# A change to a kernel

A Trainium2 kernel in raw Bass. Each change is traced through the code before it is run; then its result is given, and at the end why.

## The inputs

From the reference program:

~~~python
D_MODEL = 1024
BATCH = 1
SEQ = 512
DEPTH = 2
DEC_BATCH = 1
DEC_SEQ = 32
PAST_LEN = 256
CHUNK = 64
Q_BLOCK = 128
EPS = 1e-6
H_A = 8
A_NOPE = 64
A_ROPE = 32
A_V = 64
Q_LORA = 384
KV_LORA = 256
ROPE_THETA = 10000.0
H_B = 8
D_B = 64
H_C = 8
D_C = 64
H_IDX = 8
D_IDX = 64
TOPK_MAX = 256
NUM_BUCKETS = 32
MAX_DISTANCE = 256
N_BRANCH = 3
MIX_W = 512
D_FF = 2816
IN_SPLITS = (Q_LORA, KV_LORA, A_ROPE,
             H_B * D_B, H_B * D_B, H_B * D_B,
             H_C * D_C, D_C, D_C, H_IDX * D_IDX, D_IDX, H_IDX,
             D_MODEL, D_MODEL, D_MODEL)
IN_OFFSETS = tuple(int(o) for o in np.cumsum(IN_SPLITS)[:-1])
N_IN = int(sum(IN_SPLITS))
kernel_name = 'hybrid_mla_stickbreak_dsa_stream'
_drawn_inputs = setup_inputs
def setup_inputs(seed: int = 0) -> dict:
    key = jax.random.key(seed)
    ks = jax.random.split(key, 24)
    def nrm(k, shape, scale):
        return jax.random.normal(k, shape, jnp.float32) * scale
    def gain(k, shape):
        return 1.0 + 0.02 * jax.random.normal(k, shape, jnp.float32)
    return {
        'x_prompt': nrm(ks[0], (BATCH, SEQ, D_MODEL), 1.0),
        'x_sample': nrm(ks[1], (DEC_BATCH, DEC_SEQ, D_MODEL), 1.0),
        'cache_mla_ckv': nrm(ks[2], (DEPTH, DEC_BATCH, PAST_LEN, KV_LORA), 1.0),
        'cache_mla_krope': nrm(ks[3], (DEPTH, DEC_BATCH, PAST_LEN, A_ROPE), 1.0),
        'cache_sb_k': nrm(ks[4], (DEPTH, DEC_BATCH, PAST_LEN, H_B, D_B), 1.0),
        'cache_sb_v': nrm(ks[5], (DEPTH, DEC_BATCH, PAST_LEN, H_B, D_B), 1.0),
        'cache_dsa_k': nrm(ks[6], (DEPTH, DEC_BATCH, PAST_LEN, D_C), 1.0),
        'cache_dsa_v': nrm(ks[7], (DEPTH, DEC_BATCH, PAST_LEN, D_C), 1.0),
        'cache_dsa_kidx': nrm(ks[8], (DEPTH, DEC_BATCH, PAST_LEN, D_IDX), 1.0),
        'rel_bias': nrm(ks[9], (NUM_BUCKETS, H_C), 0.3),
        'ffn_pre_gain': gain(ks[10], (DEPTH, 2, D_MODEL)),
        'w_ffn_up': nrm(ks[11], (DEPTH, 2, D_MODEL, 2 * D_FF), D_MODEL ** -0.5),
        'w_ffn_down': nrm(ks[12], (DEPTH, 2, D_FF, D_MODEL), D_FF ** -0.5),
        'ffn_post_gain': gain(ks[13], (DEPTH, 2, D_MODEL)),
        'mix_pre_gain': gain(ks[14], (DEPTH, D_MODEL)),
        'w_in': nrm(ks[15], (DEPTH, D_MODEL, N_IN), D_MODEL ** -0.5),
        'mla_q_norm': gain(ks[16], (DEPTH, Q_LORA)),
        'w_mla_uq': nrm(ks[17], (DEPTH, Q_LORA, H_A * (A_NOPE + A_ROPE)), Q_LORA ** -0.5),
        'mla_kv_norm': gain(ks[18], (DEPTH, KV_LORA)),
        'w_mla_ukv': nrm(ks[19], (DEPTH, KV_LORA, H_A * (A_NOPE + A_V)), KV_LORA ** -0.5),
        'w_branch': nrm(ks[20], (DEPTH, N_BRANCH, MIX_W, D_MODEL), MIX_W ** -0.5),
        'w_o': nrm(ks[21], (DEPTH, D_MODEL, D_MODEL), D_MODEL ** -0.5),
        'mix_post_gain': gain(ks[22], (DEPTH, D_MODEL)),
    }
def setup_inputs(seed=0):
    import zlib
    import numpy as np
    out = dict(_drawn_inputs(seed))
    spreads = {}
    factors = {'mla_q_norm': 6.367, 'mla_kv_norm': 2.973}
    for name, (base, spread) in spreads.items():
        noise = np.random.default_rng([zlib.crc32(name.encode()), seed]).standard_normal(out[name].shape)
        drawn = base * np.exp(spread * noise) if base else spread * noise
        out[name] = __import__('jax').numpy.asarray(drawn.astype(out[name].dtype))
    for name, factor in factors.items():
        out[name] = (out[name] * factor).astype(out[name].dtype)
    return out
~~~

## The kernel

This version passes the check below. Parts that the changes do not touch are left out, as marked.

~~~python
import math
from contextlib import ExitStack
import numpy as np
import concourse.bass as bass
from concourse import mybir
F32 = mybir.dt.float32
F32R = mybir.dt.float32r
BF16 = mybir.dt.bfloat16
ALU = mybir.AluOpType
ACT = mybir.ActivationFunctionType
AX_X = mybir.AxisListType.X
P = 128
DEPTH, D, D_FF = 2, 1024, 2816
SEQ, NEW, PAST = 512, 32, 256
TOK = SEQ + NEW
HALF = TOK // 2
# ... lines 17 to 20 left out
H, DH, ROPE = 8, 64, 32
Q_LORA, KV_LORA = 384, 256
MIX = H * DH
KD, KF = D // P, D_FF // P
# ... lines 25 to 30 left out
SCALE_A = (64 + 32) ** -0.5
# ... lines 32 to 36 left out
NSLOT = 4
# ... lines 38 to 41 left out
CH_A, CH_M, CH_B = 0, CH_FFN, CH_FFN + CH_MIX
PC_FFN = 2 * KF + 2 * KD
PC_MIX = 30 + 48 + 8
PC_A, PC_M, PC_B = 0, PC_FFN, PC_FFN + PC_MIX
PC_LAYER = 2 * PC_FFN + PC_MIX
PIECE = 1408
T_FFN = (2 * KF + KD) // 2
T_MIX = 26
T_LAYER = 2 * T_FFN + T_MIX
T_A, T_M, T_B = 0, T_FFN, T_FFN + T_MIX
NORMS = {"pre_a": (0, 0, 8), "post_a": (1, 8, 8), "mix": (2, 16, 8), "q": (3, 24, 3), "kv": (4, 27, 2),
# ... lines 53 to 58 stand in the diff
N_HP = 4
N_BP = N_HP * NBLK
N_BU = N_BP + 3
MASK_AT = [0, 128, 384, 768, 1280]
MASK_W = [128, 256, 384, 512, W_S]
ACC_AT = {1: 1024, 2: 1280, 4: 1664, 3: 2176}
def mixer_tiles():
# ... lines 66 to 74 left out
FILL = [(n, a, b) for n, spans in enumerate(FILLS) for a, b in spans]
TILES = mixer_tiles()
assert len(TILES) == 2 * T_MIX
TILE = {name: i for i, name in enumerate(TILES)}
MIX_CHUNKS = ([("w_in", i, 2048, TILES[2 * i + 1]) for i in range(3)]
# ... lines 80 to 82 left out
              + [("w_mg", 3 * n + b, 1536, m) for m, (b, n) in enumerate(MERGES)]
# ... lines 84 to 89 left out
PIECE_OF = {t: i for i, t in enumerate(TILES[:7])} | {t: 11 + i for i, t in enumerate(TILES[9:28])} | {f"wo{n}": 78 + n for n in range(KD)}
VA_KEYS = [(0, 1), (2, 3), (4, 5), (6,)]
def build(nc, d):
    with ExitStack() as ctx:
# ... lines 94 to 97 left out
        PS = ctx.enter_context(nc.psum_tensor("PS", [P, 8, 512], F32))
        xT = sb("xT", [P, KD, TOK])
# ... lines 100 to 108 left out
        sq = sb("sq", [P, 2, TOK])
        rstd = sb("rstd", [P, TOK])
        eps_c = sb("eps_c", [P, 1])
# ... lines 112 to 115 left out
        sums = sb("sums", [P, 2, 2])
        rinv = sb("rinv", [P, 2, 4])
        ARENA = 35400
        arena_at = nc.sbuf_base
        arena = sb("arena", [P, ARENA])
        ones, neg_ones, neg_tri, ident, sb_mask, chunk_mask = (cst[:, i, :] for i in range(6))
        def region_r(name, at, *shape):
            return nc.alloc_sbuf_tensor_at(name, [P, *shape], F32R, offset=arena_at + 4 * at)
        def region(at, *shape):
            n = int(np.prod(shape))
            v = arena[:, at:at + n]
            if len(shape) == 2:
                v = v.rearrange("p (a b) -> p a b", a=shape[0])
            return v
        act_h = region_r("act_h", 0, KF, TOK)
        act_l = region_r("act_l", KF * TOK, KF, TOK)
        y_f = region(2 * KF * TOK, KD, TOK)
        u_l = region_r("u_l", 2 * KF * TOK, KD, TOK)
        piece_h = region_r("piece_h", (ARENA - 2 * PIECE) // 8 * 8, 2, PIECE)
        gate_s = sq
        piece_m = region_r("piece_m", ARENA - 2048, 2, 1024)
        u_norm_m = region(23448, KD, TOK)
        u_lm = region_r("u_lm", 23448, KD, TOK)
        VB = region(0, 7, 512)
        VC = region(3584, 7, DH)
        kC = region(4032, NKEY)
        qC = region(4832, 4, TOK)
        qB = region(7008, 4, TOK)
        kB = region(9184, 4, NKEY)
        kr = region(12384, NKEY)
        msk = arena[:, 13536:13536 + 784].bitcast(BF16)
        ckv = region(14320, KKV, NKEY)
        qI = region(15920, 4, SEQ + P)
        ql = region(15920, KQ, TOK)
        rope_t = region(17552, TOK)
        kI = region(18480, NKEY)
        wI = region(19280, 5, H)
        x_flat = xT[:].rearrange("p a b -> p (a b)")
        rel = x_flat[:, 0:1024].rearrange("p (a b) -> p a b", a=2)
        rstd_kv = xT[:, 0, :]
        acc = x_flat
        topw, eqv, cum = (x_flat[:, 2688 + 512 * i:3200 + 512 * i] for i in range(3))
        vw_f = region(22296, SEQ + P)
        kr_raw = region(22296, 2, TOK)
        sb_s = region(17552, 2, 1664)
        sb_a = region(20880, 2, 1280)
        sb_s3 = region(28952, 2, 512)
        sb_e = [sq[:, :, 0:512], region(27928, 2, 512)]
        VA = region(0, 7, 512)
        kA = region(9184, 4, NKEY)
        qAr = region(20184, 2, TOK)
        qAn = region(21272, 4, TOK)
        probs = [region(14320, 2, 512), region(30280, 2, 512), region(31304, 2, 512)]
        probT = [region(15344, 2, 512), region(16368, 2, 512)]
        T5 = region(17552, 4, 512)
        T5s = region(19600, 2, W_S)
        topw_tab = region(28288, NREL)
        onehot = region(NREL, NREL)
        relb = region(2 * NREL, H)
        ident_b, sb_mask_b, chunk_mask_b = (
            nc.alloc_sbuf_tensor_at(name, [P, P], BF16, offset=arena_at + 4 * at)
            for name, at in (("ident_b", 13184), ("sb_mask_b", 13312), ("chunk_mask_b", 27800)))
        o_l = [region_r(f"o_l{b}", at, 4, TOK) for b, at in enumerate((21272, 7008, 4832))]
        o_h = [region_r(f"o_h{b}", at, 4, TOK) for b, at in enumerate((11360, 27928, 13536))]
# ... lines 180 to 190 stand in the diff
            "merge_ready", "merge_step", "gate_done", "gate_out", "br_done", "br_out", "x_saved", "x_back", "init_ready", "tab_ps", "tab_sb", "u_norm", "u_high",
            "w_high", "w_low", "half_read", "gate_step", "v_step", "split", "split_c", "vw_turned", "rows_ki", "silu_done", "ropes_in", "masks_ready")}
        done = [sem("tile_done0"), sem("tile_done1")]
        vacated = [sem("tile_vacated0"), sem("tile_vacated1")]
        loaded = [sem(f"slot_loaded{i}") for i in range(NSLOT)]
        blk = ctx.enter_context(nc.Block())
        def alone(eng):
            eng.nop(nofuse=True)
        def unit(u):
            return PS[:, 2 * u:2 * u + 2, :]
        def g_of(l, c):
            return gain[:, l, c:c + 1]
# ... lines 203 to 236 left out
        def _(sp):
            sp.dma_start(xT[:], d["x"]).then_inc(S["x_in"], 16)
# ... lines 239 to 250 left out
            def ffn(l, ab, t0, c0, after):
                w0 = ab * KF
                with sp.Fori(0, 4) as i:
                    for j in range(4):
                        consumed(l, 1, t0 + i * 4 + j)
                        load(one("w_up", l, w0 + i * 4 + j + 4), 2048, c0 + j)
                for f in range(16, KF - 4):
                    consumed(l, 1, t0 + f)
                    load(one("w_up", l, w0 + f + 4), 2048, c0 + f)
# ... lines 260 to 272 left out
            def mixer(l):
                sp.wait_ge(S["xnew"], l * 24 + 16)
                sp.dma_start(d["xs"], xT[:]).then_inc(S["x_saved"], 16)
                for k in range(CH_MIX):
# ... lines 277 to 279 left out
                    else:
                        sp.wait_ge(S["br_done"], l * N_MERGE + by + 1)
                        alone(sp)
                        if by == N_MERGE - 1:
                            sp.wait_ge(S["merge_ready"], l * KD + KD)
                            alone(sp)
                            sp.dma_start(xT[:], d["xs"]).then_inc(S["x_back"], 16)
# ... lines 287 to 296 left out
            sp.dma_start(d["y"], xT[:]).then_inc(S["y_out"], 16)
            sp.wait_ge(S["y_out"], 16)
# ... lines 299 to 302 left out
        def _(pool):
# ... lines 304 to 321 left out
            for l in range(DEPTH):
# ... lines 323 to 328 left out
                def cached(dst, name):
                    pool.dma_start(dst, d[name][bass.ds(l, 1)].rearrange(
                        "l p a b -> p (l a) b" if len(dst.shape) == 3 else "l p a b -> p (l a b)")).then_inc(S["cache_in"], 16)
# ... lines 332 to 364 left out
                pool.dma_start(d["o_kr"][bass.ds(l, 1)].rearrange("l p b -> p (l b)")[:, 0:SEQ], kr[0:ROPE, 0:SEQ]).then_inc(S["rows_out"], 16)
                pool.dma_start(d["o_kr"][bass.ds(l, 1)].rearrange("l p b -> p (l b)")[:, SEQ:TOK], kr[0:ROPE, KEY_NEW:NKEY]).then_inc(S["rows_out"], 16)
# ... lines 367 to 389 left out
                alone(pool)
# ... lines 391 to 401 left out
                for m in range(KD, 2 * KD):
# ... lines 403 to 405 left out
                    if m - KD in (1, 3):
                        h0 = 4 + (m - KD - 1)
                        pool.wait_ge(S["bias_ready"], step_of(l, 1, 4 * ((h0 - 4) // 2) + 3) + 1)
                        alone(pool)
                        for h in (h0, h0 + 1):
# ... lines 411 to 414 left out
                for n, (ch, at, m) in enumerate(OUT_PIECES):
                    low(l, PC_M, 78 + n, (CH_M + ch, n % 2), at, m)
                ffn(l, PC_B, CH_B)
            pool.wait_ge(S["rows_out"], 16 * 12 * DEPTH)
            pool.wait_ge(S["rows_ki"], 16 * 2 * DEPTH)
        @blk.tensor
        def _(pe):
            mm = nc.tensor.matmul
            pe.sem_inc(vacated[0], 2)
            pe.sem_inc(vacated[1], 2)
            pe.sem_inc(S["sq_used"], 2)
            pe.sem_inc(S["root"], 1)
            for n in ("idx_rel", "idx_acc", "probs_ready", "pt_done", "pt_copied", "pv_done", "branch_out"):
# ... lines 428 to 433 left out
            for c in range(2):
                last = mm(PS[0:H, c, 0:320], relb[0:32, :], onehot[0:32, 320 * c:320 * c + 320], start=True, stop=True)
            last.then_inc(S["tab_ps"], 1)
# ... lines 437 to 441 left out
            def open_tile(l, u, turn):
                pe.wait_ge(vacated[u], l * T_LAYER + turn + 2)
            def product(u, steps, n=(0, HALF, TOK), first=True, last=True, m=P):
                ins = None
                for s, (w, x) in enumerate(steps):
                    for b in range(2):
                        ins = mm(PS[0:m, 2 * u + b, 0:n[b + 1] - n[b]], w, x[:, n[b]:n[b + 1]],
# ... lines 449 to 454 stand in the diff
                    pe.wait_ge(S["root"], l * N_NORM + j + 1)
# ... lines 456 to 461 stand in the diff
                ins.then_inc(S["sq_used"], 1)
            def sum_partitions(l, norm):
# ... lines 464 to 475 stand in the diff
                for k in range(K):
                    w = buf[:, hs, k * P:(k + 1) * P]
                    for n, x in enumerate((x_h, x_l)):
                        for b in range(2):
                            mm(PS[:, 2 * u + b, 0:HALF], w, x[k][:, HALF * b:HALF * b + HALF],
                               start=first and k == 0 and n == 0, stop=False)
                pe.wait_ge(S["w_low"], piece + 1)
                for k in range(K):
                    for b in range(2):
# ... lines 485 to 491 stand in the diff
                            before(k)
                        pe.wait_ge(S["hready"], l * 24 + h0 + k + 1)
                        for g in range(2):
                            if k == 0:
                                pe.wait_ge(S["w_high"], piece + g + 1)
                            for n, x in enumerate((x_h, x_l)):
# ... lines 498 to 503 stand in the diff
                            if q == 0:
                                pe.wait_ge(S["w_low"], piece + g + 1)
                            for b in range(2):
                                ins = mm(PS[:, 2 * g + b, 0:HALF], w_l[g][:, q * P:(q + 1) * P], x_h[q][:, HALF * b:HALF * b + HALF],
                                         start=False, stop=q == KD - 1)
                            if q == KD - 1:
                                ins.then_inc(done[g], 1)
            def ffn(l, t0, c0, p0, pre, post, h0):
                u_h, u_lo = [uT_r[:, k, 0:TOK] for k in range(KD)], [u_l[:, k, :] for k in range(KD)]
                def up(f, ch):
                    for g in range(2):
                        open_tile(l, g, t0 + f)
                        split_product(l, g, l * PC_LAYER + p0 + f * 2 + g, g, ring_r[:, ch % NSLOT, g * 1024:g * 1024 + 1024],
                                      u_h, u_lo, buf=piece_h)
# ... lines 518 to 524 stand in the diff
                        up(i * 4 + j + 1, c0 + j + 1)
                up(KF - 1, c0 + KF - 1)
                pe.wait_ge(vacated[1], l * T_LAYER + t0 + 11 + 2)
                def down(u, turn, n, ch):
                    open_tile(l, u, turn)
                    for kh in range(2):
                        if kh and u == 0:
                            pe.wait_ge(vacated[1], l * T_LAYER + t0 + KF + 2)
                        split_product(l, u, l * PC_LAYER + p0 + 2 * KF + n * 2 + kh, kh, ring_r[:, (ch + kh) % NSLOT, :],
                                      [act_h[:, 11 * kh + k, :] for k in range(11)], [act_l[:, 11 * kh + k, :] for k in range(11)],
                                      first=kh == 0, last=kh == 1, buf=piece_h)
                alone(pe)
                with pe.Fori(0, 2) as i:
                    for j in range(4):
                        down(j % 2, t0 + KF + j // 2 + i * 2, i * 4 + j, c0 + KF + 2 * j)
                sum_partitions(l, post)
# ... lines 541 to 546 stand in the diff
                    t = TILE[name]
                    open_tile(l, t % 2, T_M + t // 2)
                    product(t % 2, steps, **kw)
                def split_tile(name, x_h, x_l, chunk_of, at):
                    t, piece = TILE[name], PIECE_OF[name]
                    open_tile(l, t % 2, T_M + t // 2)
                    split_product(l, t % 2, l * PC_LAYER + PC_M + piece, piece % 2, ring_r[:, (ch + chunk_of) % NSLOT, at:at + 1024],
                                  x_h, x_l)
                for g in range(2):
                    open_tile(l, g, T_M)
                first_pair(l, l * PC_LAYER + PC_M, [ring_r[:, ch % NSLOT, g * 1024:g * 1024 + 1024] for g in range(2)], u_h, u_lo, 8,
# ... lines 558 to 567 left out
                for i in range(4):
                    piece = 7 + i
                    slot, at, _ = IN_PIECES[piece]
                    w_h, w_l = piece_m[:, piece % 2, :], ring_r[:, (ch + slot) % NSLOT, at:at + 1024]
                    pe.wait_ge(S["w_low"], l * PC_LAYER + PC_M + piece + 1)
                    for s in range(5):
                        for kk in range(2):
                            k, n = 2 * i + kk, slice(512 * kk, 512 * kk + 512)
                            for m, (x, w) in enumerate(((uT_r, w_h), (u_lm, w_h), (uT_r, w_l))):
                                ins = mm(PS[:, banks[s], :], tokens(x, k, s), w[:, n], start=k == 0 and m == 0, stop=k == KD - 1 and m == 2)
# ... lines 578 to 580 left out
                    if i == 0:
                        pe.wait_ge(vacated[TILE["vw"] % 2], l * T_LAYER + turn_of("vw") + 3)
                        alone(pe)
# ... lines 584 to 586 left out
                pe.wait_ge(S["cache_in"], (l * N_CACHE + N_CACHE) * 16)
                for name in ("v0", "v1"):
                    pe.wait_ge(vacated[TILE[name] % 2], l * T_LAYER + turn_of(name) + 3)
                for p in range(16):
                    s, h = 1 + p // 4, 2 * (p % 4)
                    k0, w = keys(s)
                    pe.wait_ge(S["idx_rel"], l * 32 + 2 * p + 2)
                    for e in range(2):
                        mm(PS[:, 6 + e, 0:w], qI[64 * e:64 * e + 64, h // 2, P * s:P * s + P], kI[64 * e:64 * e + 64, k0:k0 + w],
                           start=True, stop=True).then_inc(S["idx_done"], 1)
                    tile_span(l, f"qC{p // 4}", u_h, u_lo, IN_PIECES[11 + p // 4], 12 * (p % 4), 12 * (p % 4) + 12)
                for i in range(15, 30):
                    name = TILES[9 + i - 11]
                    split_tile(name, u_h, u_lo, IN_PIECES[i][0], IN_PIECES[i][1])
                    if name in ("ql1", "ql2", "kv0"):
                        square_sum(l, "q", ("ql1", "ql2", "kv0").index(name))
                    if name in ("qB0", "qB1"):
                        square_sum(l, "kv", ("qB0", "qB1").index(name))
# ... lines 605 to 647 left out
            def tile_span(l, name, x_h, x_l, at, a, e):
                t, piece = TILE[name], l * PC_LAYER + PC_M + PIECE_OF[name]
                u, hs = t % 2, PIECE_OF[name] % 2
                w_l = ring_r[:, (CH_M + at[0]) % NSLOT, at[1]:at[1] + 1024]
                if a == 0:
                    pe.wait_ge(vacated[u], l * T_LAYER + T_M + t // 2 + 2)
                    pe.wait_ge(S["w_high"], piece + 1)
                for j in range(a, e):
                    if j == 4 * KD:
                        pe.wait_ge(S["w_low"], piece + 1)
# ... lines 658 to 667 left out
            def merge_span(l, m, u, a, e):
                b = MERGES[m][0]
                piece = l * PC_LAYER + PC_M + 30 + 2 * m
                w_l = ring_r[:, (CH_M + 20 + m) % NSLOT, :]
                for i in range(a, e):
                    gate = i < 48
                    j, K = (i, KD) if gate else (i - 48, 4)
                    x_h, x_l = (uT_r, u_lm) if gate else (o_h[b], o_l[b])
                    hs = 0 if gate else 1
                    half = slice(HALF * (j % 2), HALF * (j % 2) + HALF)
                    if j == 0:
                        pe.wait_ge(S["w_high"], piece + hs + 1)
# ... lines 680 to 684 left out
                    if j == 4 * K:
                        pe.wait_ge(S["w_low"], piece + hs + 1)
# ... lines 687 to 695 left out
            def branch_b(l):
                nb, npv = l * N_BU, l * (N_BP + 1)
                rows = (NEW, P, P)
                def scores(u):
                    bank = pair_bank(u)
# ... lines 701 to 724 left out
                def cumulate(u):
                    bank = pair_bank(u)
# ... lines 727 to 736 left out
                    else:
                        m = rows[u - N_BP]
                        alone(pe)
                        for e in range(2):
                            for v in range(N_BP, u):
                                m2 = rows[v - N_BP]
                                mm(PS[0:m, bank + e, 0:P], neg_ones[0:m2, 0:m], soft_plus(v)[0:m2, e, :], start=False, stop=False,
                                   skip_group_check=True)
                            ins = mm(PS[0:m, bank + e, 0:P], neg_tri[0:m, 0:m], soft_plus(u)[0:m, e, :], start=False, stop=True,
                                     skip_group_check=True)
# ... lines 747 to 758 left out
                pe.wait_ge(S["root"], l * N_NORM + NORMS["kv"][0] + 2)
# ... lines 760 to 781 left out
            def attend(l, c):
                V = (VA, VC)[c]
                def scores(q):
# ... lines 785 to 790 left out
                    if s < 4:
# ... lines 792 to 795 left out
                        else:
                            for e in range(2):
                                r = 64 * e
                                mm(PS[:, e, 0:w], qAn[r:r + 64, p, qs], kA[r:r + 64, p, 0:w], start=True, stop=False,
                                   skip_group_check=True)
                            for e in range(2):
                                h = 2 * p + e
                                r4 = 32 * (h % 4)
                                mm(PS[:, e, 0:w], qAr[r4:r4 + 32, h // 4, qs], kr[r4:r4 + 32, 0:w], start=False, stop=False,
                                   skip_group_check=True)
# ... lines 806 to 810 left out
                    for e in range(2):
                        for j in range(4):
# ... lines 813 to 815 left out
                            if c == 0:
                                mm(out, qAn[r:r + 64, h // 2, SEQ:TOK], kA[r:r + 64, h // 2, k0:k0 + w], start=True, stop=False,
                                   skip_group_check=True)
# ... lines 819 to 826 left out
                def transposes(q):
# ... lines 828 to 830 left out
                    alone(pe)
# ... lines 832 to 835 left out
                def values(q):
# ... lines 837 to 841 left out
                    if s == 4:
                        alone(pe)
                    tiles = key_tiles(s)
                    for hp in range(1 if s < 4 else 4):
                        for t, (_, m, at, vt) in enumerate(tiles):
                            for e in range(2):
# ... lines 848 to 854 left out
                                ins = mm(PS[DH * e:DH * e + DH, 4 + g % 2, cols], V[0:m, vt, hv:hv + DH], pt,
                                         start=t == 0, stop=t == len(tiles) - 1, skip_group_check=True)
# ... lines 857 to 876 left out
            for l in range(DEPTH):
                ffn(l, T_A, CH_A, PC_A, "pre_a", "post_a", 0)
                mixer(l)
                ffn(l, T_B, CH_B, PC_B, "pre_b", "post_b", 16)
        N_ACT = 70
        @blk.scalar
        def _(act):
            A = nc.scalar.activation
# ... lines 885 to 887 left out
            A(topw_tab[0:H, :].rearrange("p (a b) -> p a b", a=2), PS[0:H, 0:2, 0:320], ACT.Copy).then_inc(S["tab_sb"], 1)
            act.wait_ge(S["init_ready"], 1)
            def square(l, norm, k, src, scale=1.0):
                act.wait_ge(S["sq_used"], l * N_SQ + NORMS[norm][1] + k + 1)
                b = (k + (norm == "kv")) % 2
                A(sq[:, b, :] if len(src.shape) == 2 else sq[:, b, :].rearrange("p (a b) -> p a b", a=2),
                  src, ACT.Square, scale=scale).then_inc(S["sq_ready"], 1)
# ... lines 895 to 900 stand in the diff
                for k in range(KD):
                    act.wait_ge(S["xnew"], l * 24 + v * 8 + k + 1)
                    square(l, norm, k, xT[:, k, :])
                root(l, norm)
            def filled(l, u, turn):
                act.wait_ge(done[u], l * T_LAYER + turn + 1)
            def high_input(l, u):
                for k in range(KD):
                    act.wait_ge(S["u_norm"], l * KD + k + 1)
                    A(uT_r[:, k, :], u[:, k, :], ACT.Copy).then_inc(S["u_high"], 1)
            def high(ch, i, hs, at, n, l, buf=piece_m):
                act.wait_ge(loaded[ch % NSLOT], (l * (CH_LAYER // NSLOT) + ch // NSLOT + i + 1) * 16)
                A(buf[:, hs, 0:n], ring[:, ch % NSLOT, at:at + n], ACT.Copy).then_inc(S["w_high"], 1)
            def ffn(l, t0, c0, pre, post, v):
                high(c0, 0, 0, 0, 1024, l, piece_h)
                high(c0, 0, 1, 1024, 1024, l, piece_h)
                q = l * 2 + v // 2
                c = NORMS[pre][1]
                if l == 0 and v == 0:
                    act.wait_ge(S["gain_in"], 16)
                for k in range(KD):
                    act.wait_ge(S["xnew"], l * 24 + v * 8 + k + 1)
                    A(uT_r[:, k, 0:TOK], xT[:, k, :], ACT.Copy, scale=g_of(l, c + k)).then_inc(S["u_high"], 1)
# ... lines 924 to 929 stand in the diff
                with act.Fori(0, 5) as i:
                    for j in range(4):
                        filled(l, 0, t0 + i * 4 + j)
                        high(c0 + j + 1, i, 0, 0, 1024, l, piece_h)
                        silu(i * 4 + j, j)
                        filled(l, 1, t0 + i * 4 + j)
                        high(c0 + j + 1, i, 1, 1024, 1024, l, piece_h)
                for f in (KF - 2, KF - 1):
                    filled(l, 0, t0 + f)
                    if f == KF - 2:
                        high(c0 + KF - 1, 0, 0, 0, 1024, l, piece_h)
                    else:
                        high(c0 + KF, 0, 0, 0, PIECE, l, piece_h)
                    silu(f, f)
                    filled(l, 1, t0 + f)
                    if f == KF - 2:
                        high(c0 + KF - 1, 0, 1, 1024, 1024, l, piece_h)
                    else:
                        high(c0 + KF + 1, 0, 1, 0, PIECE, l, piece_h)
                act.preload_act_table_set("sqrt_and_others")
                for n in range(KD):
                    u = n % 2
                    if n < KD - 1:
                        act.wait_ge(S["half_read"], q * KD + n + 1)
                        high(c0 + KF + 2 * n + 2, 0, 0, 0, PIECE, l, piece_h)
                    filled(l, u, t0 + KF + n // 2)
                    if n < KD - 1:
                        high(c0 + KF + 2 * n + 3, 0, 1, 0, PIECE, l, piece_h)
                    square(l, post, n, unit(u)[:, :, 0:HALF])
                    A(y_f[:, n, :].rearrange("p (a b) -> p a b", a=2), unit(u)[:, :, 0:HALF], ACT.Copy).then_inc(vacated[u], 1)
                root(l, post)
            def mixer(l):
# ... lines 962 to 970 left out
                pre_norm(l, "mix", 1)
# ... lines 972 to 981 left out
                def to_keys(name, dst, at_hand=False):
                    u = unit_of(name) if at_hand else evac(name)
                    A(dst[:, 0:HALF], PS[:, 2 * u, 0:HALF], ACT.Copy)
                    A(dst[:, HALF:SEQ], PS[:, 2 * u + 1, 0:SEQ - HALF], ACT.Copy)
                    A(dst[:, KEY_NEW:NKEY], PS[:, 2 * u + 1, SEQ - HALF:HALF], ACT.Copy).then_inc(vacated[u], 1)
                def to_queries(name, dst, scale=1.0, at_hand=False):
                    u = unit_of(name) if at_hand else evac(name)
                    A(dst.rearrange("p (a b) -> p a b", a=2), unit(u)[:, :, 0:HALF], ACT.Copy, scale=scale).then_inc(vacated[u], 1)
                to_keys("kI", kI)
                def to_blocks(name, dst):
                    u = evac(name)
                    A(dst[:, 0:HALF], PS[:, 2 * u, 0:HALF], ACT.Copy)
                    A(dst[:, HALF:SEQ], PS[:, 2 * u + 1, 0:SEQ - HALF], ACT.Copy)
                    A(dst[:, SEQ:SEQ + P].rearrange("p (a b) -> p a b", a=4),
                      PS[:, 2 * u + 1, SEQ - HALF:HALF].unsqueeze(1).broadcast_to([P, 4, NEW]), ACT.Copy).then_inc(vacated[u], 1)
# ... lines 997 to 1011 left out
                for n in range(2):
# ... lines 1013 to 1016 left out
                    A(VB[:, 2 * n:2 * n + 2, :], unit(u), ACT.Copy).then_inc(vacated[u], 1)
                act.wait_ge(S["x_saved"], 16 * (l + 1))
                i = 0
                for s in range(1, 5):
                    _, w = keys(s)
                    for h in range(H):
                        act.wait_ge(S["idx_done"], l * 32 + i + 1)
                        act.wait_ge(S["idx_acc"], l * 32 + i + 1)
                        A(rel[:, i % 2, 0:w], PS[:, 6 + i % 2, 0:w], ACT.Relu, scale=SCALE_I).then_inc(S["idx_rel"], 1)
# ... lines 1026 to 1038 left out
                for i in range(4):
                    to_queries(f"qB{i}", qB[:, i, :], scale=DH ** -0.5)
                    if i == 2:
                        act.wait_ge(S["idx_acc"], l * 32 + 34)
# ... lines 1043 to 1047 left out
                act.wait_ge(S["rows_out"], 16 * (l * 12 + 12))
                for i in range(4):
                    to_queries(f"uq{i}", qAn[:, i, :])
                    if i == 0:
                        act.wait_ge(S["sb_pv"], l * (N_BP + 1) + N_BP + 2)
                        A(qB[:, :, SEQ:TOK], PS[:, 4, 0:P].rearrange("p (a b) -> p a b", a=4), ACT.Copy).then_inc(S["sb_out"], 1)
                for i in range(4):
                    u = evac(f"kA{i}")
                    A(kA[:, i, :].rearrange("p (a b) -> p a b", a=2), unit(u)[:, :, 0:NKEY // 2], ACT.Copy).then_inc(vacated[u], 1)
                for i, kts in enumerate(VA_KEYS):
                    u = evac(f"vA{i}")
                    if len(kts) == 2:
                        A(VA[:, kts[0]:kts[0] + 2, :], unit(u), ACT.Copy).then_inc(vacated[u], 1)
                    else:
                        m = P if kts[0] < 6 else NEW
                        A(VA[0:m, kts[0], :], PS[0:m, 2 * u, :], ACT.Copy).then_inc(vacated[u], 1)
# ... lines 1064 to 1076 left out
            def gate(l, m):
# ... lines 1078 to 1080 left out
                A(gate_t.rearrange("p (a b) -> p a b", a=2), unit(u)[:, :, 0:HALF], ACT.Tanh, scale=0.5).then_inc(S["gate_out"], 1)
# ... lines 1082 to 1091 left out
            def branch_b(l):
# ... lines 1093 to 1098 left out
                def soft(u):
# ... lines 1100 to 1104 left out
                    A(e, PS[0:m, pair_bank(u):pair_bank(u) + 2, 0:w], ACT.Abs).then_inc(S["act_step"], 1)
                    act.wait_ge(S["act_step"], st + 2 * u + 1)
                    A(e, e, ACT.Exp, scale=-1.0).then_inc(S["act_step"], 1)
                    act.wait_ge(S["act_step"], st + 2 * u + 2)
                    A(e, e, ACT.Ln, bias=1.0).then_inc(S["sb_soft"], 1)
                def weights(u):
# ... lines 1111 to 1114 left out
                    A(stick_weights(u)[0:m], PS[0:m, pair_bank(u):pair_bank(u) + 2, 0:w], ACT.Exp).then_inc(S["sb_a_ready"], 1)
                def out_pair(p):
                    act.wait_ge(S["sb_pv"], npv + 4 * p + 5)
                    A(qB[:, p, 0:SEQ], PS[:, 4 + p % 2, :], ACT.Copy).then_inc(S["sb_out"], 1)
# ... lines 1119 to 1125 left out
            def attend(l, c):
                dst = (qAn, qC)[c]
                def softmax(q):
# ... lines 1129 to 1133 left out
                    for e in range(2):
                        ins = A(x[:, e, 0:w], PS[:, e, 0:w] if c == 0 else x[:, e, 0:w], ACT.Exp,
                                scale=SCALE_A if c == 0 else 1.0, bias=nbias[:, b, e:e + 1], accum_out=sums[:, b, e:e + 1])
                    ins.then_inc(S["probs_ready"], 1)
                def normalise(q):
# ... lines 1139 to 1141 left out
                    for e in range(2):
                        ins = A(probs[n % 3][:, e, 0:w], probs[n % 3][:, e, 0:w], ACT.Copy, scale=rinv[:, b, e:e + 1])
                    ins.then_inc(S["norm_ready"], 1)
                def out_pair(p):
                    g = 5 * (2 * l + c) + p
                    act.wait_ge(S["pv_done"], step_of(l, c, min(4 * p + 3, N_STEP - 1)) + 3)
                    if p < 4:
                        A(dst[:, p, 0:SEQ], PS[:, 4 + g % 2, :], ACT.Copy).then_inc(S["branch_out"], 1)
                    else:
                        A(dst[:, :, SEQ:TOK], PS[:, 4 + g % 2, 0:P].rearrange("p (a b) -> p a b", a=4),
                          ACT.Copy).then_inc(S["branch_out"], 1)
# ... lines 1153 to 1158 left out
                for i in range(N_STEP + 3):
# ... lines 1160 to 1164 left out
                    if c == 1 and 2 <= i < N_STEP + 2:
                        copy_probs(act, lambda o, x: A(o, x, ACT.Copy), l, c, i - 2)
# ... lines 1167 to 1173 left out
            for l in range(DEPTH):
                ffn(l, T_A, CH_A, "pre_a", "post_a", 0)
                mixer(l)
                ffn(l, T_B, CH_B, "pre_b", "post_b", 2)
        N_DVE = [None]
        @blk.vector
        def _(dve):
            V = nc.vector
            V.memset(eps_c[:], EPS).then_inc(S["init_ready"], 1)
            dve.wait_ge(S["x_in"], 16)
            dve.sem_inc(S["xnew"], 8)
            dve.wait_ge(S["gain_in"], 16)
            dve.wait_ge(S["consts_in"], 16)
            per = DVE_STEPS
            count = [0]
            def link(l, ins):
                count[0] += 1
# ... lines 1191 to 1210 stand in the diff
            def split_input(l, pre, n_y, k):
                dve.wait_ge(S["u_high"], (l * 3 + n_y) * KD + k + 1)
                V.scalar_tensor_tensor(out=u_l[:, k, :], in0=xT[:, k, :], scalar=g_of(l, NORMS[pre][1] + k),
                                       in1=uT_r[:, k, 0:TOK].bitcast(F32), op0=ALU.mult, op1=ALU.subtract).then_inc(S["hready"], 1)
            def post_norm(l, norm, y, half, n_y, then=None):
                c0 = NORMS[norm][1]
                for k in range(KD - 1):
                    dve.wait_ge(S["sq_ready"], l * N_SQ + c0 + k + 1)
                    if k:
# ... lines 1220 to 1229 stand in the diff
                        dve.wait_ge(S["x_back"], 16 * (l + 1))
                    V.scalar_tensor_tensor(out=xT[:, k, :], in0=y[:, k, :], scalar=0.5 if half else 1.0, in1=xT[:, k, :],
                                           op0=ALU.mult, op1=ALU.add).then_inc(S["xnew"], 1)
                scale(0)
                scale(1)
                add(0)
                add(1)
# ... lines 1237 to 1239 left out
                for k in range(2, KD):
                    scale(k)
                    if then:
                        dve.wait_ge(S["xnew"], 8 + l * 24 + n_y * 8 + k)
                        then(k - 1)
                    add(k)
                if then:
                    dve.wait_ge(S["xnew"], 8 + l * 24 + n_y * 8 + KD)
                    then(KD - 1)
            def filled(l, u, turn):
# ... lines 1250 to 1257 stand in the diff
                    dve.wait_ge(vacated[1], l * T_LAYER + t0 + f + 1)
                    V.tensor_tensor(halves(g), unit(0)[:, :, 0:HALF], halves(rstd[:]), ALU.mult).then_inc(vacated[0], 1)
                    dve.wait_ge(S["silu_done"], q * KF + f + 1)
                    V.tensor_tensor(g, g, rstd[:], ALU.mult).then_inc(S["gate_step"], 1)
                    hi = act_h[:, bass.ds(f, 1)].rearrange("p o n -> p (o n)")
                    lo = act_l[:, bass.ds(f, 1)].rearrange("p o n -> p (o n)")
                    filled(l, 1, t0 + f)
                    dve.wait_ge(S["gate_step"], q * 3 * KF + f * 3 + 1)
                    V.tensor_tensor(halves(hi), halves(g), up, ALU.mult).then_inc(S["gate_step"], 1)
                    V.tensor_tensor(halves(g), halves(g), up, ALU.mult).then_inc(S["gate_step"], 1)
                    dve.wait_ge(S["gate_step"], q * 3 * KF + f * 3 + 3)
                    V.tensor_tensor(lo, g, hi.bitcast(F32), ALU.subtract).then_inc(vacated[1], 1)
                alone(dve)
# ... lines 1271 to 1274 left out
            def mixer(l):
                pre_norm(l, "mix", 1, u_norm_m, u_lm)
# ... lines 1277 to 1279 left out
                for s in range(1, 5):
                    w = MASK_W[s]
                    a = acc[:, ACC_AT[s]:ACC_AT[s] + w]
                    for h in range(H):
                        dve.wait_ge(S["idx_rel"], l * 32 + i + 3)
                        if h == 0:
                            V.tensor_scalar(a, rel[:, i % 2, 0:w], wI[:, s, h:h + 1], None, ALU.mult).then_inc(S["idx_acc"], 1)
                        else:
                            dve.wait_ge(S["idx_acc"], l * 32 + i + 2)
                            V.scalar_tensor_tensor(out=a, in0=rel[:, i % 2, 0:w], scalar=wI[:, s, h:h + 1], in1=a, op0=ALU.mult,
                                                   op1=ALU.add).then_inc(S["idx_acc"], 1)
                        i += 1
                dve.wait_ge(S["idx_acc"], l * 32 + 34)
# ... lines 1293 to 1301 left out
                invert(l, "q")
                for k in range(KQ):
                    V.scalar_tensor_tensor(out=ql[:, k, :], in0=ql[:, k, :], scalar=g_of(l, 24 + k), in1=rstd[:],
                                           op0=ALU.mult, op1=ALU.mult).then_inc(S["lat_ready"], 1)
                invert(l, "kv", rstd_kv)
                for k in range(KKV):
                    for a, b, c in ((0, SEQ, 0), (KEY_NEW, NKEY, SEQ)):
                        V.scalar_tensor_tensor(out=ckv[:, k, a:b], in0=ckv[:, k, a:b], scalar=g_of(l, 27 + k),
                                               in1=rstd_kv[:, c:c + b - a], op0=ALU.mult, op1=ALU.mult).then_inc(S["lat_ready"], 1)
# ... lines 1311 to 1314 left out
                dve.wait_ge(S["rows_out"], 16 * (l * 12 + 12))
                for g in range(2):
                    a2 = lambda v: v.rearrange("p (a b) -> p a b", a=2)
                    for e, (name, dst) in enumerate(((f"qr{g}", qAr[:, g, :]), (f"qs{g}", rope_t))):
                        u = TILE[name] % 2
                        filled(l, u, turn_of(name))
                        V.tensor_tensor(a2(dst), unit(u)[:, :, 0:HALF], a2(ropes[:, e, :]), ALU.mult).then_inc(vacated[u], 1)
# ... lines 1322 to 1334 left out
            def merge(l, m):
                halves = lambda v: v.rearrange("p (a b) -> p a b", a=2)
# ... lines 1337 to 1341 left out
                V.scalar_tensor_tensor(out=halves(merged[:, n, :] if ph == 0 else mt), in0=halves(gate_t), scalar=1.0,
                                       in1=unit(3 if ph < 2 else 1)[:, :, 0:HALF], op0=ALU.add, op1=ALU.mult).then_inc(S["br_out"], 1)
# ... lines 1344 to 1365 left out
            def select_last(l, s, n):
# ... lines 1367 to 1376 left out
                V.tensor_scalar(msk[:, MASK_AT[s]:MASK_AT[s] + w], wk, -1.0, BIG, ALU.add, ALU.mult).then_inc(S["sel_ready"], 1)
                dve.wait_ge(S["sel_ready"], l * 4 + n)
                alone(dve)
            def rotate_keys(l):
# ... lines 1381 to 1384 left out
                V.tensor_tensor(rope_t, kr_raw[:, 0, :], ropes[:, 0, :], ALU.mult).then_inc(S["rope_step"], 1)
# ... lines 1386 to 1389 left out
            def branch_b(l):
# ... lines 1391 to 1395 left out
                for u in range(N_BU):
# ... lines 1397 to 1402 left out
                    if u < N_BP and u % 4 in (1, 2):
                        before = sb_s[:, :, 0:256] if u % 4 == 1 else sb_s[:, :, 896:1280]
# ... lines 1405 to 1408 left out
                        V.tensor_tensor(later_keys(u % 4 + 1), soft_plus(u), before, ALU.add).then_inc(S["sb_later"], 1)
# ... lines 1410 to 1412 left out
            def attend(l, c):
# ... lines 1414 to 1417 left out
                def bias(q):
# ... lines 1419 to 1440 left out
                    V.tensor_scalar(nbias[:, b, :], mx[:, b, :], -SCALE_A if c == 0 else -1.0, None, ALU.mult).then_inc(S["bias_ready"], 1)
# ... lines 1442 to 1470 left out
def shape_constants():
# ... lines 1472 to 1482 left out
    half = ROPE // 2
    inv = np.float32(10000.0) ** (-np.arange(half, dtype=np.float32) / np.float32(half))
# ... lines 1485 to 1494 left out
    at = np.concatenate([[0], np.cumsum([384, 256, 32, 512, 512, 512, 512, 64, 64, 512, 64, 8, 1024, 1024, 1024])])
# ... lines 1496 to 1576 left out
~~~

## The check

Each version is built for the chip and then run in the instruction-level simulator with its race detector on. The run must end, and the outputs must be finite and agree with the reference within bounds. A version can fail by a data race, a semaphore race, a deadlock, NaN or inf, wrong values, a read of memory that it has not written, or a refusal by the build. The simulator fills memory that was never written with NaN and refuses most reads of bytes that still belong to an earlier tile.

## Change 1, to the kernel above

~~~diff
--- before.py
+++ after.py
@@ -53,6 +53,8 @@
          "mix_post": (5, 29, 8), "pre_b": (6, 37, 8), "post_b": (7, 45, 8)}
 N_NORM, N_SQ = 8, 53
 LAG = 5
+QUARTER = TOK // 4
+SPREAD = {n: i for i, n in enumerate(("pre_a", "post_a", "mix", "mix_post", "pre_b", "post_b"))}
 STEPS = [(p, s) for p in range(4) for s in range(NBLK)] + [(4, 4)]
 N_STEP = len(STEPS)
 N_PAIR = 10
@@ -180,11 +182,12 @@
         merged_l = region_r("merged_l", 0, KD, TOK)
         merged_h = region_r("merged_h", 15712, KD, TOK)
         y_m = region(4832, KD, TOK)
+        root_q = region(30112, QUARTER)
         gate_t, mt = sq[:, 1, :], rstd[:]
         merged = xT
         S = {n: sem(n) for n in (
             "consts_in", "x_in", "gain_in", "table_out", "table_in", "xnew", "hready", "sq_ready", "sq_used",
-            "root", "inv", "yscaled", "cache_in", "rows_out", "y_out", "idx_done", "idx_rel", "idx_acc",
+            "root", "inv", "spread_first", "spread", "rstd_in", "yscaled", "cache_in", "rows_out", "y_out", "idx_done", "idx_rel", "idx_acc",
             "sel_ready", "lat_ready", "rope_step", "qr_ready", "dve_step", "act_step", "sb_done", "sb_soft",
             "sb_sp_ready", "sb_cum", "sb_later", "sb_a_ready", "sb_pv", "sb_out", "s_done", "bias_ready", "probs_ready",
             "pt_done", "pt_copied", "pv_done", "rinv_ready", "norm_ready", "branch_out", "t5_in01", "t5_in2", "t5_in3", "t5s_in",
@@ -449,6 +452,25 @@
                                  start=first and s == 0, stop=last and s == len(steps) - 1)
                 if last:
                     ins.then_inc(done[u], 1)
+            def sum_quarters(x, first, last):
+                for j in range(4):
+                    ins = mm(PS[32 * j:32 * j + 32, 4, 0:QUARTER], ones[:, 0:32], x[:, QUARTER * j:QUARTER * j + QUARTER],
+                             start=first, stop=last, skip_group_check=True)
+                return ins
+            def spread(l, norm):
+                pe.wait_ge(S["inv"], l * N_NORM + NORMS[norm][0] + 1)
+                n = l * len(SPREAD) + SPREAD[norm]
+                for half in range(2):
+                    for bank in (6, 7):
+                        j = 2 * (bank - 6) + half
+                        ins = mm(PS[:, bank, QUARTER * half:QUARTER * half + QUARTER], ones[32 * j:32 * j + 1, :],
+                                 root_q[32 * j:32 * j + 1, :], start=half == 0, stop=True, skip_group_check=True)
+                        if half == 0:
+                            ins.then_inc(S["spread_first"], 1)
+                    if half == 0:
+                        pe.wait_ge(S["spread_first"], 2 * n + 2)
+                        alone(pe)
+                ins.then_inc(S["spread"], 1)
             def square_sum(l, norm, k):
                 j, q0, K = NORMS[norm]
                 if k == 0 and norm != "kv":
@@ -456,6 +478,9 @@
                 pe.wait_ge(S["sq_ready"], l * N_SQ + q0 + k + 1)
                 if norm == "kv" and k == 0:
                     pe.wait_ge(S["idx_rel"], l * 32 + 34)
+                if norm in SPREAD:
+                    sum_quarters(sq[:, k % 2, :], k == 0, k == K - 1).then_inc(S["sq_used"], 1)
+                    return
                 for b in range(2):
                     ins = mm(PS[:, (6 if norm == "kv" else 4) + b, 0:HALF], ones, sq[:, (k + (norm == "kv")) % 2, HALF * b:HALF * b + HALF],
                              start=k == 0, stop=k == K - 1)
@@ -464,12 +489,10 @@
                 j, q0, K = NORMS[norm]
                 pe.wait_ge(S["root"], l * N_NORM + j + 1)
                 pe.wait_ge(S["sq_used"], l * N_SQ + q0 + K + 1)
-                for b in range(2):
-                    mm(PS[:, 4 + b, 0:HALF], ones, rstd[:, HALF * b:HALF * b + HALF], start=True, stop=False)
+                sum_quarters(rstd, True, False)
                 pe.wait_ge(S["sq_ready"], l * N_SQ + q0 + K)
-                for b in range(2):
-                    ins = mm(PS[:, 4 + b, 0:HALF], ones, sq[:, (K - 1) % 2, HALF * b:HALF * b + HALF], start=False, stop=True)
-                ins.then_inc(S["sq_used"], 1)
+                sum_quarters(sq[:, (K - 1) % 2, :], False, True).then_inc(S["sq_used"], 1)
+                spread(l, norm)
             def split_product(l, u, piece, hs, w_l, x_h, x_l, first=True, last=True, buf=piece_m):
                 K = len(x_h)
                 pe.wait_ge(S["w_high"], piece + 1)
@@ -485,7 +508,7 @@
                         ins = mm(PS[:, 2 * u + b, 0:HALF], w_l[:, k * P:(k + 1) * P], x_h[k][:, HALF * b:HALF * b + HALF],
                                  start=False, stop=last and k == K - 1)
                 ins.then_inc(done[u] if last else S["half_read"], 1)
-            def first_pair(l, piece, w_l, x_h, x_l, h0, buf, before=None):
+            def first_pair(l, piece, w_l, x_h, x_l, h0, buf, before=None, spread_at_end=None):
                 for k in range(KD + LAG):
                     if k < KD:
                         if before:
@@ -498,6 +521,8 @@
                                 for b in range(2):
                                     mm(PS[:, 2 * g + b, 0:HALF], buf[:, g, k * P:(k + 1) * P], x[k][:, HALF * b:HALF * b + HALF],
                                        start=k == 0 and n == 0, stop=False)
+                    if k == KD + LAG - 2 and spread_at_end:
+                        spread(l, spread_at_end)
                     if k >= LAG:
                         q = k - LAG
                         for g in range(2):
@@ -518,7 +543,7 @@
                 for g in range(2):
                     open_tile(l, g, t0)
                 first_pair(l, l * PC_LAYER + p0, [ring_r[:, c0 % NSLOT, g * 1024:g * 1024 + 1024] for g in range(2)], u_h, u_lo, h0,
-                           piece_h, lambda k: square_sum(l, pre, k))
+                           piece_h, lambda k: square_sum(l, pre, k), pre)
                 alone(pe)
                 with pe.Fori(0, 5) as i:
                     for j in range(4):
@@ -541,6 +566,7 @@
             def mixer(l):
                 for k in range(KD):
                     square_sum(l, "mix", k)
+                spread(l, "mix")
                 ch = CH_M
                 u_h, u_lo = [uT_r[:, k, :] for k in range(KD)], [u_lm[:, k, :] for k in range(KD)]
                 def tile(name, steps, **kw):
@@ -895,6 +921,9 @@
             def root(l, norm, dst=rstd[:], bank=4):
                 j, q0, K = NORMS[norm]
                 act.wait_ge(S["sq_used"], l * N_SQ + q0 + K + 2)
+                if norm in SPREAD:
+                    A(root_q, PS[:, 4, 0:QUARTER], ACT.Sqrt, scale=1.0 / (K * P), bias=eps_c[:]).then_inc(S["root"], 1)
+                    return
                 A(dst.rearrange("p (a b) -> p a b", a=2), PS[:, bank:bank + 2, 0:HALF], ACT.Sqrt, scale=1.0 / (K * P),
                   bias=eps_c[:]).then_inc(S["root"], 1)
             def pre_norm(l, norm, v):
@@ -924,6 +953,8 @@
                     square(l, pre, k, xT[:, k, :])
                 root(l, pre)
                 act.preload_act_table_set("silu_and_others")
+                act.wait_ge(S["spread"], l * len(SPREAD) + SPREAD[pre] + 1)
+                A(rstd[:].rearrange("p (a b) -> p a b", a=2), unit(3)[:, :, 0:HALF], ACT.Copy).then_inc(S["rstd_in"], 1)
                 def silu(f, j):
                     act.wait_ge(vacated[0], l * T_LAYER + t0 + f + 3)
                     A(gate_s[:, j % 2, :], gate_s[:, j % 2, :], ACT.Silu).then_inc(S["silu_done"], 1)
@@ -1191,20 +1222,24 @@
                 ins.then_inc(S["dve_step"], 1)
                 dve.wait_ge(S["dve_step"], l * per + count[0])
                 alone(dve)
+            halves = lambda v: v.rearrange("p (a b) -> p a b", a=2)
             def invert(l, norm, r=rstd[:]):
                 j = NORMS[norm][0]
                 dve.wait_ge(S["root"], l * N_NORM + j + 2)
                 V.reciprocal(r, r).then_inc(S["inv"], 1)
                 dve.wait_ge(S["inv"], l * N_NORM + j + 1)
+            def rstd_of(l, norm):
+                invert(l, norm, root_q)
+                dve.wait_ge(S["spread"], l * len(SPREAD) + SPREAD[norm] + 1)
             def pre_norm(l, norm, v, u_f, u_lo):
-                invert(l, norm)
+                rstd_of(l, norm)
                 c0 = NORMS[norm][1]
                 def rest(k):
                     dve.wait_ge(S["u_high"], (l * 3 + v) * KD + k + 1)
                     V.tensor_tensor(u_lo[:, k, 0:TOK], u_f[:, k, 0:TOK], uT_r[:, k, 0:TOK].bitcast(F32), ALU.subtract).then_inc(S["hready"], 1)
                 for k in range(KD):
-                    V.scalar_tensor_tensor(out=u_f[:, k, 0:TOK], in0=xT[:, k, :], scalar=g_of(l, c0 + k), in1=rstd[:],
-                                           op0=ALU.mult, op1=ALU.mult).then_inc(S["u_norm"], 1)
+                    V.scalar_tensor_tensor(out=halves(u_f[:, k, 0:TOK]), in0=halves(xT[:, k, :]), scalar=g_of(l, c0 + k),
+                                           in1=unit(3)[:, :, 0:HALF], op0=ALU.mult, op1=ALU.mult).then_inc(S["u_norm"], 1)
                     if k:
                         rest(k - 1)
                 rest(KD - 1)
@@ -1220,10 +1255,10 @@
                         dve.wait_ge(S["sq_used"], l * N_SQ + c0 + k + 2)
                     ins = V.tensor_tensor(rstd[:], rstd[:], sq[:, k % 2, :], ALU.add) if k else V.tensor_copy(rstd[:], sq[:, 0, :])
                     ins.then_inc(S["sq_used"], 1)
-                invert(l, norm)
+                rstd_of(l, norm)
                 def scale(k):
-                    V.scalar_tensor_tensor(out=y[:, k, :], in0=y[:, k, :], scalar=g_of(l, c0 + k), in1=rstd[:],
-                                           op0=ALU.mult, op1=ALU.mult).then_inc(S["yscaled"], 1)
+                    V.scalar_tensor_tensor(out=halves(y[:, k, :]), in0=halves(y[:, k, :]), scalar=g_of(l, c0 + k),
+                                           in1=unit(3)[:, :, 0:HALF], op0=ALU.mult, op1=ALU.mult).then_inc(S["yscaled"], 1)
                 def add(k):
                     dve.wait_ge(S["yscaled"], l * 24 + n_y * 8 + k + 1)
                     if norm == "mix_post" and k == 0:
@@ -1250,8 +1285,8 @@
                 dve.wait_ge(done[u], l * T_LAYER + turn + 1)
             def ffn(l, t0, pre, post, n_y, then):
                 q = l * 2 + n_y // 2
-                invert(l, pre)
-                halves = lambda v: v.rearrange("p (a b) -> p a b", a=2)
+                invert(l, pre, root_q)
+                dve.wait_ge(S["rstd_in"], q + 1)
                 def gated(f, j):
                     g, up = gate_s[:, j, :], unit(1)[:, :, 0:HALF]
                     filled(l, 0, t0 + f)
~~~

### Trace

1. The hunks, in order.
- Constants: `QUARTER` = 136; `SPREAD` numbers six norms 0..5, without "q" and "kv".
- `root_q = region(30112, QUARTER)`, arena words 30112..30247; new semaphores `spread_first`, `spread`, `rstd_in`.
- PE: `sum_quarters` writes bank 4, columns 0:136, in four quadrants; `spread` reads `root_q` and writes banks 6 and 7.
- `square_sum` and `sum_partitions` use `sum_quarters`; the latter ends with `spread`.
- `first_pair` calls `spread` at k = 11 of 0..12 for the ffn pre norms; `mixer` calls `spread(l, "mix")`.
- ACT: `root` writes `root_q`; ffn copies `unit(3)` to `rstd` and increments `rstd_in`.
- DVE: `rstd_of`; `pre_norm` and `scale` read `unit(3)` in place of `rstd`; ffn inverts `root_q` and waits on `rstd_in`.

2. Are the values right? Quadrant j of bank 4 receives, on all 32 partitions, the partition sum for tokens 136j..136j+135. `spread` has `j = 2 * (bank - 6) + half`: bank 6 columns 0:136 take j=0 and columns 136:272 take j=1; bank 7 takes j=2 and j=3. `unit(3)[:, :, 0:HALF]` is therefore tokens 0..543 in order. `ones[32 * j:32 * j + 1, :]` and `root_q[32 * j:32 * j + 1, :]` start on the same partition, 0, 32, 64 or 96. The layout matches `halves`.

3. Do the accumulation flags hold? The Trainium skill, "PSUM — Partial Sum Buffer", states that a first matmul clears the written-bits of its whole bank only on the quadrants it writes, and that a later matmul overwrites where the bit is clear. The four `start=first` matmuls of `sum_quarters` use different quadrants and leave each other alone. In `spread`, half 0 clears the bank on all quadrants; half 1 has `start=False`, finds columns 136:272 clear and overwrites.

4. Do two row tiles meet in one bank? That page forbids this at the same time. Half 0 puts row tile 0 in bank 6 and row tile 64 in bank 7. Half 1 puts tiles 32 and 96 there after `pe.wait_ge(S["spread_first"], 2 * n + 2)`. The PE order is pre_a (n=0), post_a, mix, mix_post, pre_b, post_b (n=5), and then l=1 from n=6 to 11. Two increments per call give waits 2, 4, ..., 24. The mix_post call is in lines left out. `spread` reaches n+1, which is what ACT and `rstd_of` wait for. `rstd_in` rises once per ffn, q = 0..3, waited as q+1.

5. Does `root_q` overlap live data? In words:
- `act_l` is 11968..23935; `y_f` and `u_l` are 23936..28287; `piece_h` starts at (35400−2816)//8*8 = 32584.
- `sb_s3` ends at 29975, `topw_tab` starts at 28288 with `NREL` unprinted, `o_h[1]` is 27928..30103, and `probs[1]` starts at 30280.

The range 30112..30247 lies in the gap between 30103 and 30280. ACT's `root` writes all 128 partitions before the reciprocal, ordered by `root`; PE reads after `inv`. The next ACT write waits on an `sq_used` value raised by a later PE matmul. The Trainium skill, "TensorE: Matmul & The Clock Gate", states that matmuls complete in program order, so the `spread` reads are finished by then.

6. Is there a wait cycle? In ffn, `spread` at k=11 needs `inv`, which needs `root`, which needs the `sq_used` from `square_sum` at k=7, already issued. In `mixer`, `spread(l, "mix")` precedes `first_pair`, so `u_norm`, `u_high` and `hready` can follow it. ACT's `spread` wait comes after its two `high` calls. `w_low` comes from Pool lines left out. No cycle appears.

7. Bank 4: ACT reads it in `root`, and the next norm sum's `start` waits for `root` at `l * N_NORM + j + 1`. That wait is unchanged and covers the read.

8. Banks 6 and 7, DVE reads against the next `spread`. `scale(k)` reads `unit(3)` in post_a. The next write is `spread(l, "mix")`, behind `inv`. That needs the mix `root`, which needs squares that waited on `xnew` from `add(7)`, and `add(7)` waits `yscaled` for `scale(7)`. That chain closes it, and the same chain holds from mix_post to pre_b and from post_b to the next pre_a. In the ffn pre norm ACT's copy reads the banks; DVE waits `rstd_in` before its later `inv`, which gates the post `spread`.

9. Banks 6 and 7, other PE writers after the mix `pre_norm`. `first_pair` waits `hready` up to k=7. `rest(7)` waits `u_high`, raised by `high_input` after `u_norm` for the last read of `unit(3)`. The index matmuls come later on PE, so they are ordered.

10. Banks 6 and 7, earlier readers before `spread(mix_post)`. `merge` reads `unit(3 if ph < 2 else 1)` on DVE, ahead of `invert` on the same engine. `invert` waits on `root`, which follows the output tiles. The lines that tie those tiles to the merges are left out. The gate's unit `u` on ACT is also left out, but any such read precedes `root` in ACT's stream.

11. The new ACT write to `rstd`: who touched `rstd` before? For pre_b, DVE accumulated into `rstd` in mix_post and PE read it in `sum_quarters(rstd, True, False)`. Both precede `spread(pre_b)` through PE's `sq_used` wait and matmul order, and ACT waits on `spread`. The alias `mt` is used before that accumulation. The readers in `gated` stand behind `rstd_in`. `rstd_in` q+1 cannot arrive early, since its `spread` needs DVE's `inv`.

12. `rstd` at the "q" norm: ACT's `root` writes `rstd`, whose last printed reader is now PE in post_a; its `sq_used` wait is raised by later matmuls. The removed `invert(l, norm)` calls survive inside `rstd_of`, so the counts of `root`, `inv` and `sq_used` are unchanged.

13. Are the operands legal?
- `scalar_tensor_tensor` now has one PSUM tensor input, which VectorE allows, and writes to SBUF.
- The output partitions 32j match the column tile, and 136 fp32 columns fit a bank.
- On an fp32 matmul with one contraction row at partition 96, the Trainium skill does not say more than that tile positions are 0/32/64/96.
- ACT's copy and DVE never read banks 6 and 7 together, because the copy is fenced by `rstd_in` and by the `xnew` chain.

14. Weighing. No printed line yields a fault that is certain or possible. The riskiest new access is the half-1 write into banks 6 and 7 from another row tile, closed by `pe.wait_ge(S["spread_first"], 2 * n + 2)`. Next comes ACT's copy into `rstd`, closed by its `spread` wait. Doubt remains over the unprinted mix_post and merge lines and over the build's view of the small matmuls. The version is expected to pass.

Verdict before the run: it passes the check (chance of passing: 72 in 100).

### Result

The version passed the check. It also gave the right result on a Trainium2 chip.

## Why change 1 passed

A near version failed with a data race:

~~~text
PsumBankConflict: PSUM bank conflict (core 0): PE WRITE(PS) and the earlier PE WRITE(PS) both use PSUM bank 6, partitions 0-31, and nothing orders them: the earlier instruction is PE instruction #123 and engine PE is only synchronized with PE instructions through #98. PSUM collision: two Tensor Engine matmuls from different row tiles (stationary operands at SBUF partitions 0 and 32, tiling mode 32x128) write the same PSUM bank quadrant (partitions 0-127 and 0-127) without ordering. The PE array runs different row tiles of one tiling mode concurrently; on trn2 this is NRT error 1004 (PSUM_COLLISION) at 4 or more fp32 columns per matmul and silently wrong sums at 1-2 columns.
[cut]
~~~

From that version to this one:

~~~diff
--- before.py
+++ after.py
@@ -188,5 +188,5 @@
         S = {n: sem(n) for n in (
             "consts_in", "x_in", "gain_in", "table_out", "table_in", "xnew", "hready", "sq_ready", "sq_used",
-            "root", "inv", "spread", "rstd_in", "yscaled", "cache_in", "rows_out", "y_out", "idx_done", "idx_rel", "idx_acc",
+            "root", "inv", "spread_first", "spread", "rstd_in", "yscaled", "cache_in", "rows_out", "y_out", "idx_done", "idx_rel", "idx_acc",
             "sel_ready", "lat_ready", "rope_step", "qr_ready", "dve_step", "act_step", "sb_done", "sb_soft",
             "sb_sp_ready", "sb_cum", "sb_later", "sb_a_ready", "sb_pv", "sb_out", "s_done", "bias_ready", "probs_ready",
@@ -460,7 +460,15 @@
             def spread(l, norm):
                 pe.wait_ge(S["inv"], l * N_NORM + NORMS[norm][0] + 1)
-                for j in (0, 2, 1, 3):
-                    ins = mm(PS[:, 6 + j // 2, QUARTER * (j % 2):QUARTER * (j % 2) + QUARTER], ones[32 * j:32 * j + 1, :],
-                             root_q[32 * j:32 * j + 1, :], start=j % 2 == 0, stop=True, skip_group_check=True)
+                n = l * len(SPREAD) + SPREAD[norm]
+                for half in range(2):
+                    for bank in (6, 7):
+                        j = 2 * (bank - 6) + half
+                        ins = mm(PS[:, bank, QUARTER * half:QUARTER * half + QUARTER], ones[32 * j:32 * j + 1, :],
+                                 root_q[32 * j:32 * j + 1, :], start=half == 0, stop=True, skip_group_check=True)
+                        if half == 0:
+                            ins.then_inc(S["spread_first"], 1)
+                    if half == 0:
+                        pe.wait_ge(S["spread_first"], 2 * n + 2)
+                        alone(pe)
                 ins.then_inc(S["spread"], 1)
             def square_sum(l, norm, k):
~~~

The weak place is `spread`. Its four matmuls take their stationary operand from `ones[32 * j:32 * j + 1, :]`, so each j is a different row tile, and two of them write each bank: bank 6 gets j = 0 and j = 1, bank 7 gets j = 2 and j = 3.

The rule stands in the message and in the Trainium skill, "PSUM — Partial Sum Buffer": different row tiles of one tiling mode may run at once and must not write one bank × quadrant without synchronisation, even at disjoint columns. Program order on PE does not supply it.

The near version issued `for j in (0, 2, 1, 3)` with no wait. The message names bank 6 and stationary operands at partitions 0 and 32, which are j = 0 and j = 1; the bank 7 matmul between them ordered nothing. At 136 columns this lies in the message's range for error 1004 (not run on a chip).

The passing version puts `ins.then_inc(S["spread_first"], 1)` on both half-0 matmuls and then `pe.wait_ge(S["spread_first"], 2 * n + 2)`. Six calls per layer over two layers give waits 2 to 24, so both have completed before j = 1 and j = 3 start.

The trace in hindsight. The forecast was right. Step 4 decided it: it found the row-tile pairs per bank and closed them on the `spread_first` wait, and step 14 ranked that access first.

Steps 4, 6 and 10 rested on left-out lines: the mix_post call, Pool's `w_low`, and the merge lines. Step 5 placed `root_q` without the size `NREL`. Step 10 closed ACT's gate read on stream order alone, with the lines that set the gate's unit left out. The pass settles these for the simulator's run, and the build accepted the one-row fp32 matmul at partition 96 that step 13 left open; the chip run gave the right result.

To carry over. When a change adds matmuls whose stationary operands start on different 32-partition rows, list bank and quadrant for each; any two row tiles of one tiling mode sharing one need a wait that covers the earlier matmul or an explicit drain between them, disjoint columns or not.
